# Transformer block with gated attention, gated convolution and per-layer embedding gate

A Trainium2 kernel in raw Bass, and a series of changes to it. Each change is traced through the code, then its result is given.

Weights stream through a ring of four slots: the sync engine loads `w_raw`, the scalar engine copies the high half into `w_hi`, the vector engine subtracts to get `w_lo`, and the tensor engine multiplies both against split activations in `mov`, `branch` or `p_mov`. The splits run `AHEAD` = 3 chunks in front of the tensor engine, and `w_landed`, `w_hi_ready`, `w_lo_ready` and `w_used` count chunks around the ring. Each group of products accumulates in PSUM; the scalar engine takes the low part in `half_out` and the vector engine adds it in `whole_out`, raising `lo_out` and `evacd`. GpSimd adds squares into `sums`, and the tensor engine's `total` reduces them over partitions for `norm`, ordered by `sum_added` and `stat_done`. Attention steps hang on positions inside the `ca` stage, and the stages after `out` form the per-layer embedding products and their gate.

## The inputs

The reference program's inputs, by name, type and shape:

~~~text
x: float32 [1, 256, 4096]
p: float32 [1, 1, 256, 256]
w_in: float32 [1, 4096, 10752]
b_in: float32 [1, 10752]
conv_w: float32 [1, 31, 2048]
conv_b: float32 [1, 2048]
conv_ln_g: float32 [1, 2048]
conv_ln_b: float32 [1, 2048]
attn_sinks: float32 [1, 32]
w_conv_out: float32 [1, 2048, 4096]
w_attn_out: float32 [1, 2048, 4096]
w_merge: float32 [1, 4096, 8192]
b_merge: float32 [1, 8192]
w_out: float32 [1, 4096, 4096]
pre_norm_g: float32 [1, 4096]
post_norm_g: float32 [1, 4096]
w_ple: float32 [1, 256, 4096]
w_ple_gate: float32 [1, 4096, 4096]
ple_norm_g: float32 [1, 4096]
~~~

## The kernel

This version passes the check below. Parts that the changes do not touch are left out, as marked.

~~~python
from contextlib import ExitStack
import numpy as np
import concourse.bass as bass
from concourse import mybir
F32 = mybir.dt.float32
F32R = mybir.dt.float32r
ALU = mybir.AluOpType
ACT = mybir.ActivationFunctionType
AX_X = mybir.AxisListType.X
P = 128
T = 256
D = 4096
DC = 2048
DKV = 256
PLE = 256
CHUNK = 64
NQ, NKV, HD = 32, 4, 64
TAPS = 31
RMS_EPS, LN_EPS = 1e-6, 1e-5
KT = D // P
KC = DC // P
CK = 4
GT = 2
GW = GT * P
RING = 4
AHEAD = RING - 1
TAKEN = 2
ND = KT // CK
NC_ = KC // CK
GA = DC // GW
GD = D // GW
XB = 3
Y_EARLY = NC_
X1_FIRST = 2
UOFF = 2
# ... lines 36 to 38 left out
V_BIN, V_BM = 0, 84
V_PRE = V_BM + 64
V_POST, V_PLEG = V_PRE + 32, V_PRE + 64
V_CB, V_LG, V_LB = V_PRE + 96, V_PRE + 112, V_PRE + 128
V_CW = V_PRE + 144
V_ALL = V_CW + 16 * TAPS
STAGES = [("kv", 2, 2 * ND), ("q", GA, GA * ND), ("ca", GA, GA * ND), ("cb", GA, GA * ND), ("ag", GA, GA * ND),
# ... lines 46 to 52 left out
CHUNKS, GROUPS = _c, _g
NCH = T // CHUNK
STEP = 3
SCORES, TURN, VALUES = 1, 4, 6
ROW_MAX, SCALED, TURNED, HEADS = 2, 3, 5, 7
SUM_X = 1
SUM_MEAN = SUM_X + KT // 2 + 1
SUM_LN = SUM_MEAN + KC // 2 + 1
SUM_OUT = SUM_LN + KC // 2 + 1
SUM_E = SUM_OUT + GD + 1
NORM_STEPS = 5
# ... lines 64 to 66 left out
def build(nc, xT, pT, vec, sinks, ident, ones, w_in, w_conv_out, w_attn_out, w_merge, w_out, w_ple, w_gate, outT):
    with ExitStack() as ctx:
        def sb(name, shape, dt, where=ctx):
            return where.enter_context(nc.sbuf_tensor(name, shape, dt))
        def sem(name):
            return ctx.enter_context(nc.semaphore(name))
# ... lines 73 to 114 left out
        def bank(name, shape):
            return ctx.enter_context(nc.psum_tensor(name, shape, F32))
# ... lines 117 to 158 left out
        def _(sp):
            def load_chunk(c, dyn, w, k0, col):
                if isinstance(dyn, int) and c + dyn < RING:
                    pass
                else:
                    sp.wait_ge(w_lo_ready, dyn + (c - RING + 1))
                sp.dma_start(w_raw[:, c % RING], rows[w][:, k0:k0 + CK, bass.ds(col, GW)]).then_inc(w_landed[c % RING], 16)
            def load_group(c, dyn, w, col, nk=ND):
                for i in range(nk):
                    load_chunk(c + i, dyn, w, CK * i, col)
            def load_stage(name, col0):
                with sp.Fori(0, GA // 2) as n:
                    for g in range(2):
                        load_group(CHUNK0[name] + g * ND, n * (2 * ND), "in", n * (2 * GW) + (col0 + g * GW))
# ... lines 173 to 199 left out
            sp.wait_ge(evacd, GROUP0["conv"])
            sp.dma_start(p_raw[:], pT.rearrange("(k p) t -> p k t", p=P)).then_inc(p_landed, 16)
            for b in range(XB):
                sp.dma_start(x_blk[:, b], xT_v[:, CK * b:CK * b + CK]).then_inc(xb_landed[b], 16)
# ... lines 204 to 219 left out
        def _(pool):
            def clear(done):
                pool.wait_ge(stat_done, done)
                nc.gpsimd.memset(sums[:], 0.0).then_inc(sum_added, 1)
            def add(src, n):
                pool.wait_ge(sum_added, n)
                nc.gpsimd.tensor_tensor(sums[:], sums[:], src, ALU.add).then_inc(sum_added, 1)
            nc.gpsimd.memset(sums[:], 0.0).then_inc(sum_added, 1)
            for i in range(KT // 2):
                pool.wait_ge(sq_ready, i + 1)
                add((s_buf, g_buf, t_lo)[i % 3][:], SUM_X + i)
            clear(1)
            with pool.Fori(0, KC // 2) as i:
                pool.wait_ge(conv_tap, i * (2 * (TAPS - 1)) + 2 * (TAPS - 1))
                add(conv[:, bass.ds(i * 2, 2)], i + SUM_MEAN)
            clear(2)
            for i in range(KC // 2):
                pool.wait_ge(sum_in, i + 1)
                add((s_buf, g_buf)[i % 2][:], SUM_LN + i)
            clear(3)
            with pool.Fori(0, GD) as j:
                pool.wait_ge(sum_in, j + (KC // 2 + 1))
                add(s_buf[:], j + SUM_OUT)
            clear(4)
            for i in range(ND):
                pool.wait_ge(x1_part, i + 1)
                pool.wait_ge(xb_landed[i % XB], 16 * (i // XB + 1))
                r = slice(CK * i, CK * i + CK)
                nc.gpsimd.tensor_tensor(feat[:, r], feat[:, r], x_blk[:, i % XB], ALU.add).then_inc(x1_ready, 1)
            with pool.Fori(0, GD) as j:
                pool.wait_ge(sum_in, j + (KC // 2 + GD + 1))
                add(s_buf[:], j + SUM_E)
            for b in range(1, ND, 2):
                pool.wait_ge(o_step, b + 1)
                r = slice(CK * b, CK * b + CK)
                nc.gpsimd.tensor_tensor(e_ft[:, r], e_ft[:, r], feat[:, r], ALU.add).then_inc(o_ready[1], 1)
        @block.scalar
        def _(act):
            def split(c, dyn=0):
                act.wait_ge(w_landed[c % RING], dyn * 16 // RING + 16 * (c // RING + 1) if isinstance(dyn, int)
                            else dyn * (16 // RING) + 16 * (c // RING + 1))
                if c >= RING or not isinstance(dyn, int):
                    act.wait_ge(w_used, dyn + (c - RING + 1))
                nc.scalar.copy(w_hi[:, c % RING], w_raw[:, c % RING]).then_inc(w_hi_ready, 1)
            def split_at(c, dyn=0):
                if c + AHEAD < CHUNKS:
                    split(c + AHEAD, dyn)
            def splits(c, dyn=0, nk=ND, hook=None, first=None, taken=TAKEN):
                for i in range(nk):
                    if first:
                        first(i)
                    if i >= taken:
                        split_at(c + i, dyn)
                    if hook:
                        hook(i)
            def between(end, dyn, *steps):
                for i in range(TAKEN):
                    split_at(end + i, dyn)
                    if i < len(steps):
                        steps[i]()
            def half_out(g, gdyn, c_end, cdyn):
                act.wait_ge(w_used, cdyn + c_end)
                if g > 0 or not isinstance(gdyn, int):
                    act.wait_ge(evacd, gdyn + g)
                nc.scalar.copy(t_lo[:], ps[:, 2 * (g % 2):2 * (g % 2) + 2, T:]).then_inc(lo_out, 1)
            def function(h, hdyn, dst, f, bias):
                act.wait_ge(scaled, hdyn + (h + 1))
                for a in range(GT):
                    last = nc.scalar.activation(dst[:, a], ps_z[:, a], f, bias=vecs[:, bass.ds(bias + a, 1)])
                last.then_inc(f_ready, 1)
            act.wait_ge(ones_landed, 16)
            nc.scalar.activation(rstd[:, 0:1], ones_sb[:, 0:1], ACT.Sqrt)
            def squares(b):
                act.wait_ge(x_landed[b], 16)
                for i in (2 * b, 2 * b + 1):
                    if i >= 3:
                        act.wait_ge(sum_added, SUM_X + i - 2)
                    nc.scalar.activation((s_buf, g_buf, t_lo)[i % 3][:], x_in[:, 2 * i:2 * i + 2], ACT.Square).then_inc(sq_ready, 1)
            def xg_high(b):
                act.wait_ge(xg_ready, b + 1)
                nc.scalar.copy(mov[:, CK * b:CK * b + CK, 0], x_in[:, CK * b:CK * b + CK]).then_inc(xg_hi, 1)
            squares(0)
            split(0)
            xg_high(0)
# ... lines 304 to 307 left out
            def kv_first(i):
                if i % 2 and i // 2 + 2 < ND:
                    xg_high(i // 2 + 2)
            def kv_hook(i):
                if i % 2 == 0 and i // 2 + 2 < ND:
                    squares(i // 2 + 2)
                if i == 2 * ND - 3:
                    act.wait_ge(norm_step, 2)
                    nc.scalar.activation(h_rstd[:], h_rstd[:], ACT.Sqrt).then_inc(root_ready, 1)
                if i >= 2 * ND - 2:
                    half_out(i - (2 * ND - 2), 0, i + 1, 0)
            splits(0, nk=2 * ND, hook=kv_hook, first=kv_first, taken=0)
            with act.Fori(0, GA // 2) as n:
                for g in range(2):
                    splits(CHUNK0["q"] + g * ND, n * (2 * ND), taken=0)
                    half_out(GROUP0["q"] + g, n * 2, CHUNK0["q"] + (g + 1) * ND, n * (2 * ND))
            with act.Fori(0, NKV) as n:
                def attention(pos):
                    for c in range(NCH):
                        nk = P if c else CHUNK
                        if pos == ROW_MAX + STEP * c:
                            act.wait_ge(m_ready, n * NCH + (c + 1))
                            for u in range(4):
                                nc.scalar.activation(probs[:, u, 0:nk], score[u][:, 0:nk], ACT.Exp, bias=negm[:, u:u + 1],
                                                     scale=HD ** -0.5, accum_out=rowsum[:, u:u + 1])
                            nc.scalar.activation(esink[:], sdiff[:], ACT.Exp).then_inc(p_exp, 1)
                        if pos == TURNED + STEP * c:
                            act.wait_ge(t_done, n * NCH + (c + 1))
                            nc.scalar.copy(probs_t[0:nk], ps_t[0:nk]).then_inc(pt_ready, 1)
                for g in range(2):
                    splits(CHUNK0["ca"] + g * ND, n * (2 * ND), hook=lambda i: attention(g * ND + i), taken=0)
                    half_out(GROUP0["ca"] + g, n * 2, CHUNK0["ca"] + (g + 1) * ND, n * (2 * ND))
            between(CHUNK0["cb"], 0)
            with act.Fori(0, GA // 2) as n:
                for g in range(2):
                    splits(CHUNK0["cb"] + g * ND, n * (2 * ND))
                    half_out(GROUP0["cb"] + g, n * 2, CHUNK0["cb"] + (g + 1) * ND, n * (2 * ND))
                    between(CHUNK0["cb"] + (g + 1) * ND, n * (2 * ND), lambda: function(
                        H0["cb"] + g, n * 2, s_buf, ACT.Sigmoid, n * (2 * GT) + (V_BIN + CB0 // P + g * GT)))
            with act.Fori(0, GA // 2) as n:
                for g in range(2):
# ... lines 349 to 351 left out
                    def gated_high():
                        act.wait_ge(b_ready, n * 2 + (g + 1))
                        nc.scalar.copy(branch[:, bass.ds(tile, GT), 0], feat[:, bass.ds(tile, GT)]).then_inc(b_hi, 1)
                    between(CHUNK0["ag"] + (g + 1) * ND, n * (2 * ND),
                            lambda: function(H0["ag"] + g, n * 2, s_buf, ACT.Silu, tile + (V_BIN + AG0 // P)), gated_high)
            with act.Fori(0, GD // 2) as i:
                act.wait_ge(u_done, GA)
                act.wait_ge(taps_landed, 16)
                act.wait_ge(sum_added, i + SUM_MEAN)
                for a in range(2):
                    nc.scalar.activation(conv[:, bass.ds(i * 2 + a, 1)], conv[:, bass.ds(i * 2 + (a + UOFF), 1)], ACT.Identity,
# ... lines 363 to 382 left out
                def gated_high():
                    act.wait_ge(b_ready, n * 2 + (GA + g + 1))
                    nc.scalar.copy(branch[:, bass.ds(tile, GT), 0], g_buf[:]).then_inc(b_hi, 1)
                between(CHUNK0["cg"] + (g + 1) * ND, n * (2 * ND),
                        lambda: function(H0["cg"] + g, n * 2, s_buf, ACT.Silu, tile + (V_BIN + CG0 // P)), gated_high)
            def ln_squares(pos):
                for i in (2 * pos - 4, 2 * pos - 3) if 2 <= pos < 6 else ():
                    act.wait_ge(ln_cent, i + 1)
                    if i >= 2:
                        act.wait_ge(sum_added, SUM_LN + i - 1)
                    nc.scalar.activation((s_buf, g_buf)[i % 2][:], conv[:, 2 * i:2 * i + 2], ACT.Square).then_inc(sum_in, 1)
            def ln_root(pos):
                if pos == ND - 1:
                    act.wait_ge(norm_step, NORM_STEPS + 2)
                    nc.scalar.activation(rstd[:], rstd[:], ACT.Sqrt).then_inc(root_ready, 1)
# ... lines 398 to 405 left out
            def y_high(i):
                if i >= ND:
                    return
                act.wait_ge(y_done, GD + 2 * 2 * (i + 1))
                nc.scalar.copy(mov[:, CK * i:CK * i + CK, 0], feat[:, CK * i:CK * i + CK]).then_inc(y_hi, 1)
            def conv_out(j, late=None):
                c, g = CHUNK0["conv"], GROUP0["conv"]
                splits(c, j * (ND + NC_))
                half_out(g, j * 2, c + ND, j * (ND + NC_))
                between(c + ND, j * (ND + NC_), lambda: function(H0["conv"], j, g_buf, ACT.Sigmoid, j * GT + V_BM))
                splits(c + ND, j * (ND + NC_), NC_, hook=late)
                half_out(g + 1, j * 2, c + ND + NC_, j * (ND + NC_))
                between(c + ND + NC_, j * (ND + NC_))
# ... lines 419 to 421 left out
            def out_group(g, j):
                half_out(GROUP0["out"] + g, j, CHUNK0["out"] + (g + 1) * ND, j * ND)
                act.wait_ge(evacd, j + (GROUP0["out"] + g + 1))
                act.wait_ge(sum_added, j + (SUM_OUT + g))
                nc.scalar.activation(s_buf[:], feat[:, bass.ds(j * GT + g * GT, GT)], ACT.Square).then_inc(sum_in, 1)
                act.wait_ge(sum_in, j + (KC // 2 + g + 1))
                for a in range(GT):
                    y = feat[:, bass.ds(j * GT + (g * GT + a), 1)]
                    nc.scalar.activation(y, y, ACT.Identity, scale=vecs[:, bass.ds(j * GT + (V_POST + g * GT + a), 1)]
                                         ).then_inc(yg_ready, 1)
                between(CHUNK0["out"] + (g + 1) * ND, j * ND)
# ... lines 433 to 435 left out
            out_group(1, 0)
            act.wait_ge(p_landed, 16)
            nc.scalar.copy(p_mov[:, :, 0], p_raw[:]).then_inc(p_hi, 1)
            with act.Fori(1, GD // 2) as n:
                for g in range(2):
                    splits(CHUNK0["out"] + g * ND, n * (2 * ND))
                    out_group(g, n * 2)
            def x1_high(i):
                if not 0 <= i < ND:
                    return
                act.wait_ge(x1_ready, i + 1)
                nc.scalar.copy(mov[:, CK * i:CK * i + CK, 0], feat[:, CK * i:CK * i + CK]).then_inc(x1_hi, 1)
                if i + XB < ND:
                    act.dma_start(x_blk[:, i % XB], xT_v[:, CK * (i + XB):CK * (i + XB + 1)]).then_inc(xb_landed[i % XB], 16)
            for i in range(GD // 2):
                if i == X1_FIRST:
                    act.wait_ge(norm_step, 2 * NORM_STEPS + 2)
                    nc.scalar.activation(rstd[:], rstd[:], ACT.Sqrt).then_inc(root_ready, 1)
                x1_high(i - X1_FIRST - 1)
                if i >= TAKEN:
                    split_at(CHUNK0["ple"] + i)
                act.wait_ge(ple_half, i + 1)
                nc.scalar.copy(e_ft[:, CK * i:CK * i + GT], ps[:, 0:2, 0:T]).then_inc(ple_out, 1)
                act.wait_ge(w_used, CHUNK0["ple"] + i + 1)
                nc.scalar.copy(e_ft[:, CK * i + GT:CK * i + CK], ps[:, 2:4, 0:T]).then_inc(ple_out, 1)
            def gate_group(g, j):
                half_out(GROUP0["gate"] + g, j, CHUNK0["gate"] + (g + 1) * ND, j * ND)
                split_at(CHUNK0["gate"] + (g + 1) * ND, j * ND)
                act.wait_ge(sum_added, j + (SUM_E + g))
                act.wait_ge(evacd, j + (GROUP0["gate"] + g + 1))
                nc.scalar.activation(s_buf[:], ps_z[:], ACT.Sigmoid).then_inc(f_ready, 1)
                split_at(CHUNK0["gate"] + (g + 1) * ND + 1, j * ND)
                act.wait_ge(e_ready, j + (g + 1))
                nc.scalar.activation(s_buf[:], e_ft[:, bass.ds(j * GT + g * GT, GT)], ACT.Square).then_inc(sum_in, 1)
                act.wait_ge(sum_in, j + (KC // 2 + GD + g + 1))
                for a in range(GT):
                    e = e_ft[:, bass.ds(j * GT + (g * GT + a), 1)]
                    nc.scalar.activation(e, e, ACT.Identity, scale=vecs[:, bass.ds(j * GT + (V_PLEG + g * GT + a), 1)]
                                         ).then_inc(eg_ready, 1)
# ... lines 475 to 488 left out
        def _(dve):
            def split(c, dyn=0):
                dve.wait_ge(w_hi_ready, dyn + (c + 1))
                nc.vector.tensor_tensor(w_lo[:, c % RING], w_raw[:, c % RING], w_hi[:, c % RING].bitcast(F32),
                                        ALU.subtract).then_inc(w_lo_ready, 1)
            def split_at(c, dyn=0):
                if c + AHEAD < CHUNKS:
                    split(c + AHEAD, dyn)
            def splits(c, dyn=0, nk=ND, hook=None, first=None, taken=TAKEN):
                for i in range(nk):
                    if first:
                        first(i)
                    if i >= taken:
                        split_at(c + i, dyn)
                    if hook:
                        hook(i)
            def between(end, dyn, *steps):
                for i in range(TAKEN):
                    split_at(end + i, dyn)
                    if i < len(steps):
                        steps[i]()
            def whole_out(g, gdyn, dst):
                dve.wait_ge(lo_out, gdyn + (g + 1))
                s = 2 * (g % 2)
                nc.vector.tensor_tensor(dst, ps[:, s:s + 2, 0:T], t_lo[:], ALU.add).then_inc(evacd, 1)
            def h_out(g, gdyn, dst):
                whole_out(g, gdyn, dst)
                dve.wait_ge(evacd, gdyn + (g + 1))
                nc.vector.tensor_tensor(dst, dst, over_tiles(GT, h_rstd), ALU.mult).then_inc(scaled, 1)
            def norm(k, n, eps, rstd=rstd):
                v, w = g_buf[:, 0], g_buf[:, 1]
                s = k * NORM_STEPS
                nc.vector.tensor_scalar(v, ps_s[:, 0:T], 1.0 / n, eps, ALU.mult, ALU.add).then_inc(norm_step, 1)
                dve.wait_ge(norm_step, s + 1)
                nc.vector.reciprocal(rstd[:], v).then_inc(norm_step, 1)
                dve.wait_ge(root_ready, k + 1)
                nc.vector.tensor_tensor(w, rstd[:], rstd[:], ALU.mult).then_inc(norm_step, 1)
                dve.wait_ge(norm_step, s + 3)
                nc.vector.scalar_tensor_tensor(out=w, in0=w, scalar=-0.5, in1=v, op0=ALU.mult, op1=ALU.mult).then_inc(norm_step, 1)
                dve.wait_ge(norm_step, s + 4)
                nc.vector.scalar_tensor_tensor(out=rstd[:], in0=w, scalar=1.5, in1=rstd[:], op0=ALU.add, op1=ALU.mult
                                               ).then_inc(norm_step, 1)
                dve.wait_ge(norm_step, s + 5)
            def low(dst, whole, high):
                return nc.vector.tensor_tensor(dst, whole, high.bitcast(F32), ALU.subtract)
            def over_tiles(k, rstd=rstd):
                return rstd[:].unsqueeze(1).to_broadcast([P, k, T])
            def gain(b):
                dve.wait_ge(sq_ready, 2 * b + 2)
                for t in range(CK * b, CK * b + CK):
                    last = nc.vector.tensor_scalar(x_in[:, t], x_in[:, t], vecs[:, V_PRE + t:V_PRE + t + 1], None, ALU.mult)
                last.then_inc(xg_ready, 1)
            def xg_low(b):
                dve.wait_ge(xg_hi, b + 1)
                r = slice(CK * b, CK * b + CK)
                low(mov[:, r, 1], x_in[:, r], mov[:, r, 0]).then_inc(mov_ready, 1)
            dve.wait_ge(vec_landed, 16)
            gain(0)
            split(0)
            xg_low(0)
            split(1)
            gain(1)
            split(2)
            xg_low(1)
            def kv_hook(i):
                if i // 2 + 2 < ND:
                    (xg_low if i % 2 else gain)(i // 2 + 2)
                if i == 2 * ND - 3:
                    dve.wait_ge(stat_done, 1)
                    norm(0, D, RMS_EPS, h_rstd)
                if i >= 2 * ND - 2:
                    g = i - (2 * ND - 2)
                    h_out(g, 0, kv_t[:, GT * g:GT * g + GT])
                    dve.wait_ge(scaled, g + 1)
                    for a in range(GT * g, GT * g + GT):
                        bias = V_BIN + K0 // P + a
                        last = nc.vector.tensor_scalar(kv_t[:, a], kv_t[:, a], vecs[:, bias:bias + 1], None, ALU.add)
                    last.then_inc(kv_ready, 1)
            splits(0, nk=2 * ND, hook=kv_hook, taken=0)
            with dve.Fori(0, GA // 2) as n:
                for g in range(2):
                    splits(CHUNK0["q"] + g * ND, n * (2 * ND), taken=0)
                    h_out(GROUP0["q"] + g, n * 2, feat[:, bass.ds(n * (2 * GT) + g * GT, GT)])
            dve.wait_ge(vt_done, 1)
            for a, src in enumerate((ps_t, ps_sc)):
                nc.vector.tensor_copy(v_tok[0:CHUNK, 0, a * P:a * P + P], src[0:CHUNK, 0])
                nc.vector.tensor_copy(v_tok[:, 1:NCH, a * P:a * P + P], src[:, 1:NCH]).then_inc(vt_copied, 1)
            dve.wait_ge(att_landed, 32)
            nc.vector.tensor_scalar(nsink[:], sink[:], -1.0, None, ALU.mult).then_inc(vt_copied, 1)
            nc.vector.memset(probs[:], 0.0).then_inc(o_evacd, 1)
            dve.wait_ge(vt_copied, 3)
            dve.wait_ge(kd_landed, 64)
            dve.wait_ge(scaled, H0["ca"])
            with dve.Fori(0, NKV) as n:
                for a in range(4):
# ... lines 584 to 588 left out
                def head_out(c):
                    dve.wait_ge(pv_done, n * NCH + (c + 1))
                    nc.vector.tensor_scalar(feat[:, bass.ds(n * 4, 4), c * CHUNK:(c + 1) * CHUNK], ps_o[:, :, 0:CHUNK], 1.0, None,
                                            ALU.mult).then_inc(o_evacd, 1)
                def attention(pos):
                    for c in range(NCH):
                        nk = P if c else CHUNK
                        s, st = n * (4 * NCH), 4 * c
                        if pos == ROW_MAX + STEP * c:
                            dve.wait_ge(sc_done, n * NCH + (c + 1))
                            nc.vector.tensor_reduce(smax[:, 0:2], ps_sc[:, 0:2, 0:nk], AX_X, ALU.max)
                            nc.vector.tensor_reduce(smax[:, 2:4], ps_sc2[:, 0:2, 0:nk], AX_X, ALU.max).then_inc(att_step, 1)
                            dve.wait_ge(att_step, s + (st + 1))
                            nc.vector.scalar_tensor_tensor(out=negm[:], in0=smax[:], scalar=-(HD ** -0.5), in1=nsink[:, bass.ds(n, 1)],
                                                           op0=ALU.mult, op1=ALU.min).then_inc(att_step, 1)
                            dve.wait_ge(att_step, s + (st + 2))
                            nc.vector.tensor_tensor(sdiff[:], sink[:, bass.ds(n, 1)], negm[:], ALU.add).then_inc(m_ready, 1)
                        if pos == SCALED + STEP * c:
                            dve.wait_ge(p_exp, n * NCH + (c + 1))
                            nc.vector.tensor_tensor(denom[:], rowsum[:], esink[:], ALU.add).then_inc(att_step, 1)
                            dve.wait_ge(att_step, s + (st + 3))
                            nc.vector.reciprocal(rden[:], denom[:]).then_inc(att_step, 1)
                            dve.wait_ge(att_step, s + (st + 4))
                            for u in range(4):
                                last = nc.vector.tensor_scalar(probs[:, u, 0:nk], probs[:, u, 0:nk], rden[:, u:u + 1], None, ALU.mult)
                            last.then_inc(p_norm, 1)
                        if pos == HEADS + STEP * c:
                            head_out(c)
                for g in range(2):
                    splits(CHUNK0["ca"] + g * ND, n * (2 * ND), hook=lambda i: attention(g * ND + i), taken=0)
                    tile = n * (2 * GT) + g * GT
                    h_out(GROUP0["ca"] + g, n * 2, conv[:, bass.ds(tile + UOFF, GT)])
                head_out(NCH - 1)
                dve.wait_ge(o_evacd, n * NCH + (NCH + 1))
            between(CHUNK0["cb"], 0)
            dve.wait_ge(scaled, H0["cb"])
            with dve.Fori(0, GA // 2) as n:
                for g in range(2):
                    splits(CHUNK0["cb"] + g * ND, n * (2 * ND))
                    tile = n * (2 * GT) + g * GT
                    h_out(GROUP0["cb"] + g, n * 2, ps_z[:])
                    def gate_a():
                        dve.wait_ge(f_ready, n * 2 + (Z0["cb"] + g + 1))
                        for a in range(GT):
                            u = conv[:, bass.ds(tile + (UOFF + a), 1)]
                            last = nc.vector.scalar_tensor_tensor(
                                out=u, in0=u, scalar=vecs[:, bass.ds(tile + (V_BIN + CA0 // P + a), 1)],
                                in1=s_buf[:, a:a + 1], op0=ALU.add, op1=ALU.mult)
                        last.then_inc(u_done, 1)
                    between(CHUNK0["cb"] + (g + 1) * ND, n * (2 * ND), gate_a)
            with dve.Fori(0, GA // 2) as n:
                for g in range(2):
# ... lines 641 to 644 left out
                    def gate_o():
                        dve.wait_ge(f_ready, n * 2 + (Z0["ag"] + g + 1))
                        nc.vector.tensor_tensor(o, o, s_buf[:], ALU.mult).then_inc(b_ready, 1)
                    def gated_low():
                        dve.wait_ge(b_hi, n * 2 + (g + 1))
                        low(branch[:, bass.ds(tile, GT), 1], o, branch[:, bass.ds(tile, GT), 0]).then_inc(b_done, 1)
                    between(CHUNK0["ag"] + (g + 1) * ND, n * (2 * ND), gate_o, gated_low)
            with dve.Fori(0, GD // 2) as i:
# ... lines 653 to 684 left out
                def gate_conv():
                    dve.wait_ge(ln_act, n * 4 + (2 * g + 2))
                    dve.wait_ge(f_ready, n * 2 + (Z0["cg"] + g + 1))
                    nc.vector.tensor_tensor(g_buf[:], g_buf[:], s_buf[:], ALU.mult).then_inc(b_ready, 1)
                def gated_low():
                    dve.wait_ge(b_hi, n * 2 + (GA + g + 1))
                    low(branch[:, bass.ds(tile, GT), 1], g_buf[:], branch[:, bass.ds(tile, GT), 0]).then_inc(b_done, 1)
# ... lines 692 to 712 left out
            def y_low(i):
                if i >= ND:
                    return
                dve.wait_ge(y_hi, i + 1)
                r = slice(CK * i, CK * i + CK)
                low(mov[:, r, 1], feat[:, r], mov[:, r, 0]).then_inc(mov_ready, 1)
            def conv_out(j, late=None):
# ... lines 720 to 726 left out
                dve.wait_ge(evacd, gd + (g + 2))
                nc.vector.tensor_tensor(s_buf[:], s_buf[:], g_buf[:], ALU.mult).then_inc(y_done, 1)
                dve.wait_ge(y_done, j * 2 + (GD + 1))
                y = feat[:, bass.ds(j * GT, GT)]
                nc.vector.tensor_tensor(y, y, s_buf[:], ALU.add).then_inc(y_done, 1)
                between(c + ND + NC_, j * (ND + NC_))
            with dve.Fori(0, GD - 1) as j:
# ... lines 734 to 740 left out
            between(CHUNK0["out"] + 2 * ND, 0)
            dve.wait_ge(p_hi, 1)
            low(p_mov[:, :, 1], p_raw[:], p_mov[:, :, 0]).then_inc(p_ready, 1)
            with dve.Fori(1, GD // 2) as n:
                for g in range(2):
                    splits(CHUNK0["out"] + g * ND, n * (2 * ND))
                    whole_out(GROUP0["out"] + g, n * 2, feat[:, bass.ds(n * (2 * GT) + g * GT, GT)])
                    between(CHUNK0["out"] + (g + 1) * ND, n * (2 * ND))
            def x1_scale(i):
                if 0 <= i < ND:
                    dve.wait_ge(yg_ready, CK * (i + 1))
                    y = feat[:, CK * i:CK * i + CK]
                    nc.vector.tensor_tensor(y, y, over_tiles(CK), ALU.mult).then_inc(x1_part, 1)
            def x1_low(i):
                if 0 <= i < ND:
                    dve.wait_ge(x1_hi, i + 1)
                    r = slice(CK * i, CK * i + CK)
                    low(mov[:, r, 1], feat[:, r], mov[:, r, 0]).then_inc(mov_ready, 1)
            def x1(pos):
                if pos == X1_FIRST:
                    dve.wait_ge(stat_done, 4)
                    norm(2, D, RMS_EPS)
                    x1_scale(0)
# ... lines 764 to 771 left out
            def gate_group(g, j):
                whole_out(GROUP0["gate"] + g, j, ps_z[:])
                split_at(CHUNK0["gate"] + (g + 1) * ND, j * ND)
                dve.wait_ge(f_ready, j + (Z0["gate"] + g + 1))
                e = e_ft[:, bass.ds(j * GT + g * GT, GT)]
                nc.vector.tensor_tensor(e, e, s_buf[:], ALU.mult).then_inc(e_ready, 1)
                split_at(CHUNK0["gate"] + (g + 1) * ND + 1, j * ND)
# ... lines 779 to 792 left out
            for b in range(ND):
                r = slice(CK * b, CK * b + CK)
                nc.vector.tensor_tensor(e_ft[:, r], e_ft[:, r], over_tiles(CK), ALU.mult).then_inc(o_step, 1)
                if b % 2:
                    dve.wait_ge(o_step, b)
                    r = slice(CK * (b - 1), CK * b)
                    nc.vector.tensor_tensor(e_ft[:, r], e_ft[:, r], feat[:, r], ALU.add).then_inc(o_ready[0], 1)
        @block.tensor
        def _(pe):
            def products(c, dyn, g, operand, kt0, last_kt, i=0):
                slot, s = c % RING, 2 * (g % 2)
                for a in range(GT):
                    for k in range(CK):
                        kt = kt0 + k
                        nc.tensor.matmul(ps[:, s + a, :], w_hi[:, slot, k, a * P:a * P + P], operand[:, kt],
                                         start=(kt == 0), stop=False, skip_group_check=True)
                        last = nc.tensor.matmul(ps[:, s + a, T:], w_lo[:, slot, k, a * P:a * P + P], operand[:, kt, 0],
                                                start=False, stop=(kt == last_kt), skip_group_check=True)
                last.then_inc(w_used, 1)
            def group(c, dyn, g, gdyn, operand, nk=ND, block_ready=None, hook=None):
                if g >= 2 or not isinstance(gdyn, int):
                    pe.wait_ge(evacd, gdyn + (g - 1))
                for i in range(nk):
                    pe.wait_ge(w_lo_ready, dyn + (c + i + 1))
                    if block_ready is not None:
                        pe.wait_ge(mov_ready, block_ready + i + 1)
                    products(c + i, dyn, g, operand, CK * i, CK * nk - 1)
                    if hook:
                        hook(i)
            def total(src, out):
                for a in range(GT):
                    last = nc.tensor.matmul(out, ones_sb[:], src[:, a], start=(a == 0), stop=(a == 1),
                                            skip_group_check=True)
                return last
            for b in range(ND):
                pe.wait_ge(mov_ready, b + 1)
                for g in range(2):
                    if b == ND - 2 and g == 1:
                        pe.wait_ge(ones_landed, 16)
                        pe.wait_ge(sum_added, SUM_X + KT // 2)
                        total(sums, ps_s[:, 0:T]).then_inc(stat_done, 1)
                    pe.wait_ge(w_lo_ready, 2 * b + g + 1)
                    products(2 * b + g, 0, g, mov, CK * b, KT - 1)
            def stage(name, n, hook=None):
                for g in range(2):
                    group(CHUNK0[name] + g * ND, n * (2 * ND), GROUP0[name] + g, n * 2, mov,
                          hook=(lambda i: hook(g * ND + i)) if hook else None)
# ... lines 840 to 843 left out
            for a, dst in enumerate((ps_t, ps_sc)):
                for c in range(NCH):
                    t0, nk = (c - 1) * CHUNK if c else 0, P if c else CHUNK
                    last = nc.tensor.transpose(dst[0:nk, c, :], kv_t[:, GT + a, t0:t0 + nk], ident_sb[:])
            last.then_inc(vt_done, 1)
            with pe.Fori(0, NKV) as n:
                def attention(pos):
                    for c in range(NCH):
                        t0, nk = (c - 1) * CHUNK if c else 0, P if c else CHUNK
                        if pos == TURN + STEP * c:
                            pe.wait_ge(p_norm, n * NCH + (c + 1))
                            for u in range(4):
                                last = nc.tensor.transpose(ps_t[:, u, :], probs[:, u, :], ident_sb[:])
                            last.then_inc(t_done, 1)
                        if pos == VALUES + STEP * c:
                            pe.wait_ge(vt_copied, 3)
                            pe.wait_ge(pt_ready, n * NCH + (c + 1))
                            pe.wait_ge(o_evacd, n * NCH + (c + 1))
                            for h in range(2):
                                last = nc.tensor.matmul(ps_o[HD * h:HD * h + HD, :, 0:CHUNK], v_st[0:nk, c, :],
                                                        probs_t[0:nk, 2 * h:2 * h + 2, :].rearrange("k a (b t) -> k (a b) t", t=CHUNK),
                                                        start=True, stop=True)
                            last.then_inc(pv_done, 1)
                    for c in range(NCH):
                        t0, nk = (c - 1) * CHUNK if c else 0, P if c else CHUNK
                        if pos == SCORES + STEP * c:
                            if c == 0:
                                pe.wait_ge(staged, n + 1)
                            for u in range(4):
                                h, pair = u // 2, u % 2
                                last = nc.tensor.matmul(score[u][:, 0:nk],
                                                        q_st[HD * h:HD * h + HD, c, 2 * pair:2 * pair + 2].rearrange("d a t -> d (a t)"),
                                                        k_st[HD * h:HD * h + HD, t0:t0 + nk], start=True, stop=True)
                            last.then_inc(sc_done, 1)
                stage("ca", n, attention)
            with pe.Fori(0, GA // 2) as n:
# ... lines 880 to 883 left out
                group(CHUNK0["attn"], j * (ND + NC_), GROUP0["attn"], j * 2, mov)
                pe.wait_ge(b_done, GA)
                group(CHUNK0["attn"] + ND, j * (ND + NC_), GROUP0["attn"] + 1, j * 2, branch, NC_)
            def layer_norm(i):
                if i == 1:
                    pe.wait_ge(sum_added, SUM_MEAN + KC // 2)
                    total(sums, ps_s[:, 0:T]).then_inc(stat_done, 1)
                if i == ND - 2:
                    pe.wait_ge(sum_added, SUM_LN + KC // 2)
                    total(sums, ps_s[:, 0:T]).then_inc(stat_done, 1)
            group(CHUNK0["cg"], 0, GROUP0["cg"], 0, mov, hook=layer_norm)
            group(CHUNK0["cg"] + ND, 0, GROUP0["cg"] + 1, 0, mov)
            with pe.Fori(1, GA // 2) as n:
                stage("cg", n)
            with pe.Fori(0, GD) as j:
                group(CHUNK0["conv"], j * (ND + NC_), GROUP0["conv"], j * 2, mov)
# ... lines 900 to 903 left out
            with pe.Fori(1, GD // 2) as n:
                for g in range(2):
                    group(CHUNK0["out"] + g * ND, n * (2 * ND), GROUP0["out"] + g, n * 2, mov)
            pe.wait_ge(p_ready, 1)
            for i in range(GD // 2):
                c = CHUNK0["ple"] + i
                pe.wait_ge(w_lo_ready, c + 1)
                for s in range(2):
                    if i == 0:
                        pe.wait_ge(evacd, GROUP0["ple"] + s - 1)
                    else:
                        pe.wait_ge(ple_out, 2 * i + s - 1)
                    for a in range(GT):
                        for k in range(2):
# ... lines 918 to 920 left out
                            nc.tensor.matmul(acc, hi, p_mov[:, k, 0], start=(k == 0), stop=False)
                            nc.tensor.matmul(acc, hi, p_mov[:, k, 1], start=False, stop=False)
                            last = nc.tensor.matmul(acc, lo, p_mov[:, k, 0], start=False, stop=(k == 1))
                    last.then_inc(w_used if s else ple_half, 1)
                if i == X1_FIRST - 1:
                    pe.wait_ge(sum_added, SUM_OUT + GD)
                    total(sums, ps_s[:, 0:T]).then_inc(stat_done, 1)
            pe.wait_ge(ple_out, GD - 1)
            group(CHUNK0["gate"], 0, GROUP0["gate"], 0, mov, block_ready=2 * ND)
            pe.wait_ge(ple_out, GD)
            group(CHUNK0["gate"] + ND, 0, GROUP0["gate"] + 1, 0, mov)
            with pe.Fori(1, GD // 2) as n:
                for g in range(2):
                    group(CHUNK0["gate"] + g * ND, n * (2 * ND), GROUP0["gate"] + g, n * 2, mov)
            pe.wait_ge(sum_added, SUM_E + GD)
            total(sums, ps_s[:, 0:T]).then_inc(stat_done, 1)
def kernel(**inputs):
    import concourse.bacc as bacc
    from concourse.bass_utils import run_bass_kernel_spmd
    def lay(name, shape=None):
        a = np.asarray(inputs[name])[0]
        return np.ascontiguousarray(a if shape is None else a.reshape(shape))
    def columns(name):
        return np.asarray(inputs[name])[0].reshape(-1, P).T
    taps = np.asarray(inputs["conv_w"])[0].reshape(TAPS, KC, P).transpose(2, 1, 0).reshape(P, KC * TAPS)
    vec = np.concatenate([columns(n) for n in ("b_in", "b_merge", "pre_norm_g", "post_norm_g", "ple_norm_g",
                                               "conv_b", "conv_ln_g", "conv_ln_b")] + [taps], axis=1)
    heads = np.asarray(inputs["attn_sinks"])[0].reshape(NKV, 2, 2, 2).transpose(2, 0, 3, 1).reshape(2, NKV * 4)
    arrays = {
        "xT": np.ascontiguousarray(np.asarray(inputs["x"])[0].T),
        "pT": np.ascontiguousarray(np.asarray(inputs["p"])[0, 0].T),
        "vec": np.ascontiguousarray(vec),
        "sinks": np.ascontiguousarray(np.repeat(heads, CHUNK, axis=0)),
        "ident": np.eye(P, dtype=np.float32),
        "ones": np.ones((P, P), np.float32),
        "w_in": lay("w_in"), "w_conv_out": lay("w_conv_out"), "w_attn_out": lay("w_attn_out"),
        "w_merge": lay("w_merge"), "w_out": lay("w_out"), "w_ple": lay("w_ple"), "w_gate": lay("w_ple_gate"),
    }
    nc = bacc.Bacc("TRN2", target_bir_lowering=False, num_devices=1)
    args = [nc.dram_tensor(f"{n}_dram", a.shape, mybir.dt.from_np(a.dtype), kind="ExternalInput").ap() for n, a in arrays.items()]
    out = nc.dram_tensor("outT_dram", (D, T), F32, kind="ExternalOutput").ap()
    build(nc, *args, out)
    r = run_bass_kernel_spmd(nc, [{f"{n}_dram": a for n, a in arrays.items()}], core_ids=[0])
    return np.ascontiguousarray(r.results[0]["outT_dram"].T)[None]
~~~

## The check

Each version is built for the chip and then run in the instruction-level simulator with its race detector on. The run must end, and the outputs must be finite and agree with the reference within bounds. A version can fail by a data race (a PSUM bank conflict among them), a semaphore race, a deadlock, NaN or inf, wrong values, a read of memory that it has not written, or a refusal by the build. The simulator fills memory that was never written with NaN and refuses most reads of bytes that still belong to an earlier tile.

## Change 1, to the kernel above

~~~diff
--- before.py
+++ after.py
@@ -225,9 +225,13 @@
                 pool.wait_ge(sum_added, n)
                 nc.gpsimd.tensor_tensor(sums[:], sums[:], src, ALU.add).then_inc(sum_added, 1)
             nc.gpsimd.memset(sums[:], 0.0).then_inc(sum_added, 1)
-            for i in range(KT // 2):
-                pool.wait_ge(sq_ready, i + 1)
-                add((s_buf, g_buf, t_lo)[i % 3][:], SUM_X + i)
+            for b in range(ND):
+                pool.wait_ge(xg_hi, b + 1)
+                r = slice(CK * b, CK * b + CK)
+                nc.gpsimd.tensor_tensor(mov[:, r, 1], x_in[:, r], mov[:, r, 0].bitcast(F32), ALU.subtract).then_inc(mov_ready, 1)
+                for i in (2 * b, 2 * b + 1):
+                    pool.wait_ge(sq_ready, i + 1)
+                    add((s_buf, g_buf)[i % 2][:], SUM_X + i)
             clear(1)
             with pool.Fori(0, KC // 2) as i:
                 pool.wait_ge(conv_tap, i * (2 * (TAPS - 1)) + 2 * (TAPS - 1))
@@ -292,9 +296,9 @@
             def squares(b):
                 act.wait_ge(x_landed[b], 16)
                 for i in (2 * b, 2 * b + 1):
-                    if i >= 3:
-                        act.wait_ge(sum_added, SUM_X + i - 2)
-                    nc.scalar.activation((s_buf, g_buf, t_lo)[i % 3][:], x_in[:, 2 * i:2 * i + 2], ACT.Square).then_inc(sq_ready, 1)
+                    if i >= 2:
+                        act.wait_ge(sum_added, SUM_X + i - 1)
+                    nc.scalar.activation((s_buf, g_buf)[i % 2][:], x_in[:, 2 * i:2 * i + 2], ACT.Square).then_inc(sq_ready, 1)
             def xg_high(b):
                 act.wait_ge(xg_ready, b + 1)
                 nc.scalar.copy(mov[:, CK * b:CK * b + CK, 0], x_in[:, CK * b:CK * b + CK]).then_inc(xg_hi, 1)
@@ -538,21 +542,15 @@
                 for t in range(CK * b, CK * b + CK):
                     last = nc.vector.tensor_scalar(x_in[:, t], x_in[:, t], vecs[:, V_PRE + t:V_PRE + t + 1], None, ALU.mult)
                 last.then_inc(xg_ready, 1)
-            def xg_low(b):
-                dve.wait_ge(xg_hi, b + 1)
-                r = slice(CK * b, CK * b + CK)
-                low(mov[:, r, 1], x_in[:, r], mov[:, r, 0]).then_inc(mov_ready, 1)
             dve.wait_ge(vec_landed, 16)
             gain(0)
             split(0)
-            xg_low(0)
             split(1)
             gain(1)
             split(2)
-            xg_low(1)
             def kv_hook(i):
-                if i // 2 + 2 < ND:
-                    (xg_low if i % 2 else gain)(i // 2 + 2)
+                if i % 2 == 0 and i // 2 + 2 < ND:
+                    gain(i // 2 + 2)
                 if i == 2 * ND - 3:
                     dve.wait_ge(stat_done, 1)
                     norm(0, D, RMS_EPS, h_rstd)
~~~

The change moves the low-half subtraction into `mov[:, r, 1]` from the vector engine's `xg_low` to the GpSimd loop that adds the squares, and rotates those squares through `s_buf` and `g_buf` only. Two things are to be checked: whether the waits on `xg_hi`, `sq_ready`, `sum_added` and `mov_ready` form no cycle, and whether each square buffer is added before `squares` rewrites it.

`gain(b)` waits for `sq_ready` 2b + 2 and raises `xg_ready`, `xg_high(b)` waits for that and raises `xg_hi`, and GpSimd then writes `mov[:, r, 1]` and adds squares 2b and 2b + 1. Those squares wait for adds 2b - 2 and 2b - 1, both in GpSimd block b - 1. For b from 3, `squares(b)` stands at i = 2b - 4, behind `xg_high(b - 1)` at i = 2b - 5; `kv_first` starts with block 2, so `xg_high(1)` stands before the loop. The scalar `split(i + 3)` needs `w_used` i, so chunk i - 1 and block (i - 1) // 2, two blocks behind the newest `xg_high` up to i = 12; the last one, `xg_high(7)`, stands at i = 11. `total` stands ahead of chunk 13 and waits for the adds of block 7; the newest split before `squares(7)`, `gain(7)` and `xg_high(7)` is `split(13)`, which needs `w_used` 10, and chunks 0 to 12 give 13. Every other wait points to an earlier step, and no cycle closes.

The memset makes `sum_added` 1, and add i raises it to i + 2. Square i waits for `SUM_X + i - 1` = i, so add i - 2 has finished reading the same buffer, since the rotation has period 2. `norm` reuses `g_buf` only after `stat_done` 1, which follows `sum_added` 17, all sixteen adds.

Verdict: it passes the check.

Result: the version passed the check.

## Change 2, to the kernel above

~~~diff
--- before.py
+++ after.py
@@ -819,18 +819,18 @@
                     products(c + i, dyn, g, operand, CK * i, CK * nk - 1)
                     if hook:
                         hook(i)
-            def total(src, out):
+            def total(src, n_src, out):
                 for a in range(GT):
-                    last = nc.tensor.matmul(out, ones_sb[:], src[:, a], start=(a == 0), stop=(a == 1),
+                    last = nc.tensor.matmul(out, ones_sb[:], src[:, a], start=(n_src == 0 and a == 0), stop=(a == 1),
                                             skip_group_check=True)
                 return last
             for b in range(ND):
+                if b == ND - 1:
+                    pe.wait_ge(ones_landed, 16)
+                    pe.wait_ge(sum_added, SUM_X + KT // 2)
+                    total(sums, 0, ps_s[:, 0:T]).then_inc(stat_done, 1)
                 pe.wait_ge(mov_ready, b + 1)
                 for g in range(2):
-                    if b == ND - 2 and g == 1:
-                        pe.wait_ge(ones_landed, 16)
-                        pe.wait_ge(sum_added, SUM_X + KT // 2)
-                        total(sums, ps_s[:, 0:T]).then_inc(stat_done, 1)
                     pe.wait_ge(w_lo_ready, 2 * b + g + 1)
                     products(2 * b + g, 0, g, mov, CK * b, KT - 1)
             def stage(name, n, hook=None):
@@ -887,10 +887,10 @@
             def layer_norm(i):
                 if i == 1:
                     pe.wait_ge(sum_added, SUM_MEAN + KC // 2)
-                    total(sums, ps_s[:, 0:T]).then_inc(stat_done, 1)
+                    total(sums, 0, ps_s[:, 0:T]).then_inc(stat_done, 1)
                 if i == ND - 2:
                     pe.wait_ge(sum_added, SUM_LN + KC // 2)
-                    total(sums, ps_s[:, 0:T]).then_inc(stat_done, 1)
+                    total(sums, 0, ps_s[:, 0:T]).then_inc(stat_done, 1)
             group(CHUNK0["cg"], 0, GROUP0["cg"], 0, mov, hook=layer_norm)
             group(CHUNK0["cg"] + ND, 0, GROUP0["cg"] + 1, 0, mov)
             with pe.Fori(1, GA // 2) as n:
@@ -924,7 +924,7 @@
                     last.then_inc(w_used if s else ple_half, 1)
                 if i == X1_FIRST - 1:
                     pe.wait_ge(sum_added, SUM_OUT + GD)
-                    total(sums, ps_s[:, 0:T]).then_inc(stat_done, 1)
+                    total(sums, 0, ps_s[:, 0:T]).then_inc(stat_done, 1)
             pe.wait_ge(ple_out, GD - 1)
             group(CHUNK0["gate"], 0, GROUP0["gate"], 0, mov, block_ready=2 * ND)
             pe.wait_ge(ple_out, GD)
@@ -933,7 +933,7 @@
                 for g in range(2):
                     group(CHUNK0["gate"] + g * ND, n * (2 * ND), GROUP0["gate"] + g, n * 2, mov)
             pe.wait_ge(sum_added, SUM_E + GD)
-            total(sums, ps_s[:, 0:T]).then_inc(stat_done, 1)
+            total(sums, 0, ps_s[:, 0:T]).then_inc(stat_done, 1)
 def kernel(**inputs):
     import concourse.bacc as bacc
     from concourse.bass_utils import run_bass_kernel_spmd
~~~

The change gives `total` an `n_src` argument that enters its `start` flag, and moves the first `total` from between the two products of block `ND - 2` to before block `ND - 1`. Two things are to be checked: whether the first matmul of every `total` still starts its accumulation, and whether the tensor engine reaches the moved `total` without needing work queued behind the `stat_done` wait of `norm(0, ...)`.

All five calls read `total(sums, 0, ps_s[:, 0:T])`. With `n_src` 0, `start=(n_src == 0 and a == 0)` is true for a = 0 and false for a = 1. The first matmul of each `total` clears and overwrites, the second accumulates, and `stat_done` rises once per call in the old sequence. The first place holds.

`norm(0, D, RMS_EPS, h_rstd)` runs in the vector `kv_hook` at i = 13, behind `split(16)`. To reach b = 7 the tensor engine needs chunks 0 to 13: `w_lo_ready` 14 comes from the vector `split(13)` at i = 10, and `mov_ready` 7 from `xg_low(6)` at i = 9. `sum_added` 17 needs `squares(7)`, at scalar i = 10 behind `split(13)`, which needs `w_used` 10. The vector `split(16)` needs the scalar `split(16)`, which needs `w_used` 13; the tensor engine has raised 14 when it stands at `total`. Nothing it needs lies behind `norm`, so `stat_done` reaches 1 and both queues go on.

Verdict: it passes the check.

Result: the version passed the check.

## Change 3, on top of change 1

~~~diff
--- before.py
+++ after.py
@@ -321,10 +321,12 @@
                 if i >= 2 * ND - 2:
                     half_out(i - (2 * ND - 2), 0, i + 1, 0)
             splits(0, nk=2 * ND, hook=kv_hook, first=kv_first, taken=0)
+            between(2 * ND, 0)
             with act.Fori(0, GA // 2) as n:
                 for g in range(2):
-                    splits(CHUNK0["q"] + g * ND, n * (2 * ND), taken=0)
+                    splits(CHUNK0["q"] + g * ND, n * (2 * ND))
                     half_out(GROUP0["q"] + g, n * 2, CHUNK0["q"] + (g + 1) * ND, n * (2 * ND))
+                    between(CHUNK0["q"] + (g + 1) * ND, n * (2 * ND))
             with act.Fori(0, NKV) as n:
                 def attention(pos):
                     for c in range(NCH):
@@ -339,9 +341,9 @@
                             act.wait_ge(t_done, n * NCH + (c + 1))
                             nc.scalar.copy(probs_t[0:nk], ps_t[0:nk]).then_inc(pt_ready, 1)
                 for g in range(2):
-                    splits(CHUNK0["ca"] + g * ND, n * (2 * ND), hook=lambda i: attention(g * ND + i), taken=0)
+                    splits(CHUNK0["ca"] + g * ND, n * (2 * ND), hook=lambda i: attention(g * ND + i))
                     half_out(GROUP0["ca"] + g, n * 2, CHUNK0["ca"] + (g + 1) * ND, n * (2 * ND))
-            between(CHUNK0["cb"], 0)
+                    between(CHUNK0["ca"] + (g + 1) * ND, n * (2 * ND))
             with act.Fori(0, GA // 2) as n:
                 for g in range(2):
                     splits(CHUNK0["cb"] + g * ND, n * (2 * ND))
@@ -444,6 +446,8 @@
                 for g in range(2):
                     splits(CHUNK0["out"] + g * ND, n * (2 * ND))
                     out_group(g, n * 2)
+            act.wait_ge(p_landed, 16)
+            nc.scalar.copy(p_mov[:, :, 0], p_raw[:]).then_inc(p_hi, 1)
             def x1_high(i):
                 if not 0 <= i < ND:
                     return
@@ -563,10 +567,12 @@
                         last = nc.vector.tensor_scalar(kv_t[:, a], kv_t[:, a], vecs[:, bias:bias + 1], None, ALU.add)
                     last.then_inc(kv_ready, 1)
             splits(0, nk=2 * ND, hook=kv_hook, taken=0)
+            between(2 * ND, 0)
             with dve.Fori(0, GA // 2) as n:
                 for g in range(2):
-                    splits(CHUNK0["q"] + g * ND, n * (2 * ND), taken=0)
+                    splits(CHUNK0["q"] + g * ND, n * (2 * ND))
                     h_out(GROUP0["q"] + g, n * 2, feat[:, bass.ds(n * (2 * GT) + g * GT, GT)])
+                    between(CHUNK0["q"] + (g + 1) * ND, n * (2 * ND))
             dve.wait_ge(vt_done, 1)
             for a, src in enumerate((ps_t, ps_sc)):
                 nc.vector.tensor_copy(v_tok[0:CHUNK, 0, a * P:a * P + P], src[0:CHUNK, 0])
@@ -613,12 +619,12 @@
                         if pos == HEADS + STEP * c:
                             head_out(c)
                 for g in range(2):
-                    splits(CHUNK0["ca"] + g * ND, n * (2 * ND), hook=lambda i: attention(g * ND + i), taken=0)
+                    splits(CHUNK0["ca"] + g * ND, n * (2 * ND), hook=lambda i: attention(g * ND + i))
                     tile = n * (2 * GT) + g * GT
                     h_out(GROUP0["ca"] + g, n * 2, conv[:, bass.ds(tile + UOFF, GT)])
+                    between(CHUNK0["ca"] + (g + 1) * ND, n * (2 * ND))
                 head_out(NCH - 1)
                 dve.wait_ge(o_evacd, n * NCH + (NCH + 1))
-            between(CHUNK0["cb"], 0)
             dve.wait_ge(scaled, H0["cb"])
             with dve.Fori(0, GA // 2) as n:
                 for g in range(2):
~~~

The change makes the `q` and `ca` stages leave `TAKEN` splits to `between` on both engines, and adds a copy of `p_raw` into `p_mov[:, :, 0]` after the scalar engine's `out` loop. Two things are to be checked: whether both engines split every chunk exactly once and in order, without a circular wait, and whether every read of `p_mov[:, :, 0]` is ordered against the added copy.

`splits(0, nk=2 * ND, ...)` ends with chunk 18, `between(2 * ND, 0)` splits 19 and 20, and `q` resumes at i = 2 with 16 + 2 + 3 = 21. Every group of `q` and `ca` that starts at c splits c + 5 to c + 10, then `between` gives c + 11 and c + 12; the last `ca` group replaces the removed `between(CHUNK0["cb"], 0)`. Both engines hold the same sequence. For a group ending at `end`, `split(end + 4)` needs `w_used` `end + 1`, the next group's first chunk. That chunk needs its `w_lo`, split at i = 5, and `evacd` only through the group before the finished one. Inside `ca`, the tensor hooks up to there wait on scalar and vector steps at positions no later than 14 or ahead of the pass, all issued before `between`. No circle closes.

The last `out_group` ends with `split(CHUNK0["ple"] + 4)`, which waits for `w_used` `CHUNK0["ple"] + 1`. The added copy therefore follows the reads of `ple` pass 0, and `low`, which raised `p_ready` before them. Pass 1 waits for `ple_out` 1, raised behind the copy on the FIFO scalar queue.

Verdict: it passes the check.

Result: the version passed the check.

## Change 4, to the kernel above

~~~diff
--- before.py
+++ after.py
@@ -225,9 +225,13 @@
                 pool.wait_ge(sum_added, n)
                 nc.gpsimd.tensor_tensor(sums[:], sums[:], src, ALU.add).then_inc(sum_added, 1)
             nc.gpsimd.memset(sums[:], 0.0).then_inc(sum_added, 1)
-            for i in range(KT // 2):
-                pool.wait_ge(sq_ready, i + 1)
-                add((s_buf, g_buf, t_lo)[i % 3][:], SUM_X + i)
+            for b in range(ND):
+                pool.wait_ge(xg_hi, b + 1)
+                r = slice(CK * b, CK * b + CK)
+                nc.gpsimd.tensor_tensor(mov[:, r, 1], x_in[:, r], mov[:, r, 0].bitcast(F32), ALU.subtract).then_inc(mov_ready, 1)
+                for i in (2 * b, 2 * b + 1):
+                    pool.wait_ge(sq_ready, i + 1)
+                    add((s_buf, g_buf)[i % 2][:], SUM_X + i)
             clear(1)
             with pool.Fori(0, KC // 2) as i:
                 pool.wait_ge(conv_tap, i * (2 * (TAPS - 1)) + 2 * (TAPS - 1))
~~~

The change makes the GpSimd loop compute `mov[:, r, 1]`, increment `mov_ready`, and add squares from `s_buf` and `g_buf` in turn, leaving the scalar and vector code as printed. Two things are to be checked: whether the buffer added for each `i` is the one `squares` filled for that `i`, and whether `mov[:, r, 1]` has one writer and `mov_ready` one increment per block.

The scalar `squares` fills `(s_buf, g_buf, t_lo)[i % 3]`, while GpSimd now adds `(s_buf, g_buf)[i % 2]`. For i = 0 and 1 the two agree. For i = 2 the square is in `t_lo` and GpSimd adds `s_buf`, so the sums are wrong from there. This fault belongs to GpSimd's block 1, behind everything it does for block 0.

The vector engine still runs `xg_low(0)`: it waits for `xg_hi` 1, writes `mov[:, r, 1]` for tiles 0 to 3 and increments `mov_ready`. GpSimd's first pass waits for the same `xg_hi` 1 and writes the same tiles. Through `xg_hi` and `xg_ready` GpSimd knows only that `gain(0)` has finished; no wait puts its write before or after `xg_low(0)`. These are two unordered writes to `mov`, met in block 0, ahead of the wrong buffer. Both subtract the same operands, but `mov_ready` rises twice per block, so after block 0 the tensor engine's wait for 2 can pass while block 1 is unwritten.

Verdict: it fails with a data race.

Result: the version failed with a data race.

~~~text
RaceCondition: Single-core race (core 0)
WRITE(mov) without proper synchronization with prior op WRITE(mov) which is DVE instruction #6, but this WRITE is only synchronized with DVE instructions through #4.
Prior Instruction I-3563 : DVE TensorTensor wait:S[xg_hi]>=1 out=[dt.float32r@mov_set+256:[[16384, 128], [512, 4], [1, 256]]] in=[dt.float32@x_in_set:[[8192, 128], [1, 1024]], dt.float32@mov_set:[[16384, 128], [512, 4], [1, 256]]] op=AluOpType.subtract  update:S[mov_ready]++1
Current Instruction I-1208 :  PL TensorTensor wait:S[xg_hi]>=1 out=[dt.float32r@mov_set+256:[[16384, 128], [512, 4], [1, 256]]] in=[dt.float32@x_in_set:[[8192, 128], [1, 1024]], dt.float32@mov_set:[[16384, 128], [512, 4], [1, 256]]] op=AluOpType.subtract  update:S[mov_ready]++1
~~~

## Change 5, on top of change 3

~~~diff
--- before.py
+++ after.py
@@ -446,8 +446,6 @@
                 for g in range(2):
                     splits(CHUNK0["out"] + g * ND, n * (2 * ND))
                     out_group(g, n * 2)
-            act.wait_ge(p_landed, 16)
-            nc.scalar.copy(p_mov[:, :, 0], p_raw[:]).then_inc(p_hi, 1)
             def x1_high(i):
                 if not 0 <= i < ND:
                     return
@@ -823,18 +821,18 @@
                     products(c + i, dyn, g, operand, CK * i, CK * nk - 1)
                     if hook:
                         hook(i)
-            def total(src, out):
+            def total(src, n_src, out):
                 for a in range(GT):
-                    last = nc.tensor.matmul(out, ones_sb[:], src[:, a], start=(a == 0), stop=(a == 1),
+                    last = nc.tensor.matmul(out, ones_sb[:], src[:, a], start=(n_src == 0 and a == 0), stop=(a == 1),
                                             skip_group_check=True)
                 return last
             for b in range(ND):
+                if b == ND - 1:
+                    pe.wait_ge(ones_landed, 16)
+                    pe.wait_ge(sum_added, SUM_X + KT // 2)
+                    total(sums, 0, ps_s[:, 0:T]).then_inc(stat_done, 1)
                 pe.wait_ge(mov_ready, b + 1)
                 for g in range(2):
-                    if b == ND - 2 and g == 1:
-                        pe.wait_ge(ones_landed, 16)
-                        pe.wait_ge(sum_added, SUM_X + KT // 2)
-                        total(sums, ps_s[:, 0:T]).then_inc(stat_done, 1)
                     pe.wait_ge(w_lo_ready, 2 * b + g + 1)
                     products(2 * b + g, 0, g, mov, CK * b, KT - 1)
             def stage(name, n, hook=None):
@@ -891,10 +889,10 @@
             def layer_norm(i):
                 if i == 1:
                     pe.wait_ge(sum_added, SUM_MEAN + KC // 2)
-                    total(sums, ps_s[:, 0:T]).then_inc(stat_done, 1)
+                    total(sums, 0, ps_s[:, 0:T]).then_inc(stat_done, 1)
                 if i == ND - 2:
                     pe.wait_ge(sum_added, SUM_LN + KC // 2)
-                    total(sums, ps_s[:, 0:T]).then_inc(stat_done, 1)
+                    total(sums, 0, ps_s[:, 0:T]).then_inc(stat_done, 1)
             group(CHUNK0["cg"], 0, GROUP0["cg"], 0, mov, hook=layer_norm)
             group(CHUNK0["cg"] + ND, 0, GROUP0["cg"] + 1, 0, mov)
             with pe.Fori(1, GA // 2) as n:
@@ -928,7 +926,7 @@
                     last.then_inc(w_used if s else ple_half, 1)
                 if i == X1_FIRST - 1:
                     pe.wait_ge(sum_added, SUM_OUT + GD)
-                    total(sums, ps_s[:, 0:T]).then_inc(stat_done, 1)
+                    total(sums, 0, ps_s[:, 0:T]).then_inc(stat_done, 1)
             pe.wait_ge(ple_out, GD - 1)
             group(CHUNK0["gate"], 0, GROUP0["gate"], 0, mov, block_ready=2 * ND)
             pe.wait_ge(ple_out, GD)
@@ -937,7 +935,7 @@
                 for g in range(2):
                     group(CHUNK0["gate"] + g * ND, n * (2 * ND), GROUP0["gate"] + g, n * 2, mov)
             pe.wait_ge(sum_added, SUM_E + GD)
-            total(sums, ps_s[:, 0:T]).then_inc(stat_done, 1)
+            total(sums, 0, ps_s[:, 0:T]).then_inc(stat_done, 1)
 def kernel(**inputs):
     import concourse.bacc as bacc
     from concourse.bass_utils import run_bass_kernel_spmd
~~~

The change removes the copy into `p_mov[:, :, 0]` after the scalar `out` loop, gives `total` an `n_src` argument, and moves the first `total` to before block `ND - 1`. Two things are to be checked: whether the moved `total` can get its `sum_added` count and raise `stat_done` without a circular wait, and whether the remaining copy fills `p_mov[:, :, 0]` and raises `p_hi` before `low` reads it.

The moved `total` waits for `sum_added` 17, all sixteen GpSimd adds. Adds 14 and 15 follow the GpSimd subtraction of block 7, which needs `xg_high(7)` at scalar i = 11. That needs `gain(7)` at vector i = 10 and `squares(7)` at scalar i = 10; the newest split before them is `split(13)`, which needs `w_used` 10. The tensor engine stands at `total` after chunks 0 to 13, so `w_used` can reach 14. The vector `norm` at i = 13 follows `split(16)`, whose scalar half needs `w_used` 13. Nothing that `total` needs is queued behind `norm` or behind the scalar wait for `norm_step` 2. Every call passes `n_src` 0, so `start` equals a == 0.

The remaining copy follows `out_group(1, 0)`: it waits for `p_landed` 16, fills `p_mov[:, :, 0]` and raises `p_hi` to 1. The vector engine runs `between(CHUNK0["out"] + 2 * ND, 0)`, the same splits that the scalar engine makes before the copy, then `dve.wait_ge(p_hi, 1)` and `low`. The tensor engine waits for `p_ready` 1 before `ple`.

Verdict: it passes the check.

Result: the version passed the check.

## Change 6, on top of change 3

~~~diff
--- before.py
+++ after.py
@@ -446,8 +446,6 @@
                 for g in range(2):
                     splits(CHUNK0["out"] + g * ND, n * (2 * ND))
                     out_group(g, n * 2)
-            act.wait_ge(p_landed, 16)
-            nc.scalar.copy(p_mov[:, :, 0], p_raw[:]).then_inc(p_hi, 1)
             def x1_high(i):
                 if not 0 <= i < ND:
                     return
@@ -750,6 +748,8 @@
                     splits(CHUNK0["out"] + g * ND, n * (2 * ND))
                     whole_out(GROUP0["out"] + g, n * 2, feat[:, bass.ds(n * (2 * GT) + g * GT, GT)])
                     between(CHUNK0["out"] + (g + 1) * ND, n * (2 * ND))
+            dve.wait_ge(p_hi, 1)
+            low(p_mov[:, :, 1], p_raw[:], p_mov[:, :, 0]).then_inc(p_ready, 1)
             def x1_scale(i):
                 if 0 <= i < ND:
                     dve.wait_ge(yg_ready, CK * (i + 1))
~~~

The change removes the scalar engine's copy into `p_mov[:, :, 0]` after the `out` loop and adds, after the vector engine's `out` loop, a `low` into `p_mov[:, :, 1]` that increments `p_ready`. Two things are to be checked: whether the remaining copy satisfies both waits on `p_hi`, and whether the tensor engine's wait on `p_ready` orders its reads of `p_mov[:, k, 1]` after every write there.

The copy after `out_group(1, 0)` remains and raises `p_hi` to 1. Both vector waits ask for `p_hi` 1, one before the `out` loop and one after it, and the count never falls. The first place holds.

`low(p_mov[:, :, 1], ...)` now runs twice, and `p_ready` goes to 1 and then 2. The tensor engine waits for `p_ready` 1 alone, which covers the first write. The second `low` follows the vector `split(CHUNK0["ple"] + 4)`, whose scalar half waits for `w_used` `CHUNK0["ple"] + 1`; it therefore comes after `ple` pass 0. Pass 1 waits for `w_lo_ready` `CHUNK0["ple"] + 2`, raised by an earlier split, and for `ple_out` 1, raised by the scalar engine. Neither is raised behind the second `low`, so the read of `p_mov[:, k, 1]` in pass 1 and that write are unordered.

Both writes subtract the same operands, so the bytes written are equal; what is broken is the detector's rule that a read be synchronized with a prior write.

Verdict: it fails with a data race.

Result: the version failed with a data race.

~~~text
RaceCondition: Single-core race (core 0)
READ(p_mov) without proper synchronization with prior op WRITE(p_mov) which is DVE instruction #1908, but this READ is only synchronized with DVE instructions through #1905.
Prior Instruction I-6007 : DVE TensorTensor wait:S[p_hi]>=1 out=[dt.float32r@p_mov_set+256:[[1024, 128], [512, 2], [1, 256]]] in=[dt.float32@p_raw_set:[[512, 128], [1, 512]], dt.float32@p_mov_set:[[1024, 128], [512, 2], [1, 256]]] op=AluOpType.subtract  update:S[p_ready]++1
Current Instruction I-9650 :  PE Matmult out=[dt.float32@ps_set:[[2048, 128], [1, 256]]] in=[dt.float32r@p_mov_set+256:[[1024, 128], [1, 256]], dt.float32r@w_hi_set+1024:[[4096, 128], [1, 128]]] start_tensor_calc=False stop_tensor_calc=False tile_size=(128, 128) tile_position=(0, 0) 
Prior Instruction Traceback:
  File 
~~~
